# A change to a kernel

A Trainium2 kernel in Tile. Each change is traced through the code before it is run; then its result is given, and at the end why.

## The inputs

From the reference program:

~~~python
D_MODEL = 1024
BATCH = 1
SEQ = 256
DEPTH = 2
N_EVEN = (DEPTH + 1) // 2
N_ODD = DEPTH // 2
HEAD_DIM = 64
CONV_W = 3
A_W = D_MODEL // 2
B_W = D_MODEL - A_W
POOL_WINDOWS = (2, 4, 8, 16)
N_POOL = len(POOL_WINDOWS)
POOL_G = B_W // N_POOL
EV_IN_W = 3 * A_W + B_W
MIX_W = A_W + B_W
H_FOX = D_MODEL // (2 * HEAD_DIM)
H_MOBA = D_MODEL // (2 * HEAD_DIM)
H_ATT = H_FOX + H_MOBA
ATT_W = H_ATT * HEAD_DIM
OD_IN_W = 3 * ATT_W + H_FOX
ATTN_SCALE = HEAD_DIM ** -0.5
FOX_Q_BLOCK = 128
MOBA_BLOCK = 256
MOBA_TOPK = 3
MOBA_Q_CHUNK = 32
T5_BUCKETS = 32
T5_MAX_DIST = 128
FORGET_BIAS_INIT = 2.0
D_FF = 2816
RMS_EPS = 1e-6
kernel_name = "hybrid_conv_pool_fox_moba_trunk"
_drawn_inputs = setup_inputs
def setup_inputs(seed: int = 0) -> dict:
    key = jax.random.key(seed)
    ks = jax.random.split(key, 17)
    f32 = jnp.float32
    def nrm(k, shape, scale):
        return jax.random.normal(k, shape, f32) * scale
    out_scale = (2 * DEPTH) ** -0.5
    return {
        "x": nrm(ks[0], (BATCH, SEQ, D_MODEL), 1.0),
        "mix_norm_g": 1.0 + nrm(ks[1], (DEPTH, D_MODEL), 0.05),
        "ffn_norm_g": 1.0 + nrm(ks[2], (DEPTH, D_MODEL), 0.05),
        "final_norm_g": 1.0 + nrm(ks[3], (D_MODEL,), 0.05),
        "ev_w_in": nrm(ks[4], (N_EVEN, D_MODEL, EV_IN_W), D_MODEL ** -0.5),
        "ev_conv_w": nrm(ks[5], (N_EVEN, CONV_W, A_W), CONV_W ** -0.5),
        "ev_pool_w": nrm(ks[6], (N_EVEN, N_POOL, POOL_G, POOL_G), POOL_G ** -0.5),
        "ev_pool_scale": 1.0 + nrm(ks[7], (N_EVEN, B_W), 0.1),
        "ev_w_out": nrm(ks[8], (N_EVEN, MIX_W, D_MODEL), MIX_W ** -0.5 * out_scale),
        "od_w_in": nrm(ks[9], (N_ODD, D_MODEL, OD_IN_W), D_MODEL ** -0.5),
        "od_b_f": FORGET_BIAS_INIT + nrm(ks[10], (N_ODD, H_FOX), 0.5),
        "od_w_out": nrm(ks[11], (N_ODD, ATT_W, D_MODEL), ATT_W ** -0.5 * out_scale),
        "rel_bias": nrm(ks[12], (T5_BUCKETS, H_MOBA), 0.5),
        "ffn_w_in": nrm(ks[13], (DEPTH, D_MODEL, 2 * D_FF), D_MODEL ** -0.5),
        "ffn_conv_w": nrm(ks[14], (DEPTH, CONV_W, D_FF), CONV_W ** -0.5),
        "ffn_conv_b": nrm(ks[15], (DEPTH, D_FF), 0.02),
        "ffn_w_out": nrm(ks[16], (DEPTH, D_FF, D_MODEL), D_FF ** -0.5 * out_scale),
    }
def setup_inputs(seed=0):
    import zlib
    import numpy as np
    out = dict(_drawn_inputs(seed))
    spreads = {}
    factors = {'od_b_f': 20.175, 'ffn_conv_b': 7.556}
    for name, (base, spread) in spreads.items():
        noise = np.random.default_rng([zlib.crc32(name.encode()), seed]).standard_normal(out[name].shape)
        drawn = base * np.exp(spread * noise) if base else spread * noise
        out[name] = jnp.asarray(drawn.astype(out[name].dtype))
    for name, factor in factors.items():
        out[name] = (out[name] * factor).astype(out[name].dtype)
    return out
~~~

## The kernel

This version passes the check below.

~~~python
import math
from contextlib import ExitStack
import numpy as np
import concourse.bass as bass
import concourse.tile as tile
from concourse import mybir
from concourse.masks import make_identity
from concourse._compat import with_exitstack
F32 = mybir.dt.float32
F32R = mybir.dt.float32r
AF = mybir.ActivationFunctionType
ALU = mybir.AluOpType
PSUM = bass.MemoryType.PSUM
DRAM = bass.MemoryType.DRAM
P = 128
T = 256
D = 1024
NK = D // P
DFF = 2816
NF = DFF // P
NG = 4
GROUPS = (0, 2, 3, 1)
WINDOWS = (2, 4, 8, 16)
PAD = 16
NH = 8
NPAIR = 8
HD = 64
EPS = 1e-6
BIG = 1e30
LAG = 4
PRIO = 200
ORDERED = {mybir.EngineType.PE}
WARM = 4
BLK = 1024
STAGED = 8
SPLIT = 7
LOOK = 6
TAIL = 3
LEAD = 8
FIRST = LEAD + T + 512
V_MIX, V_FFN, V_FIN, V_EC, V_PS, V_FC, V_FB = 0, 16, 32, 40, 52, 56, 188
V_N = 232
@with_exitstack
def trunk(ctx, tc, a, out):
    nc = tc.nc
    pool = lambda name, bufs, **k: ctx.enter_context(tc.tile_pool(name=name, bufs=bufs, **k))
    ctx.enter_context(tc.manual_schedule(engines=ORDERED))
    const = pool("const", 1)
    stg = pool("stg", STAGED)
    wgt = pool("wgt", SPLIT)
    hgp = pool("hgp", 1)
    nrm = pool("nrm", 2)
    drp = pool("drp", 1, space=DRAM)
    psA = pool("psA", 4, space=PSUM)
    psB = pool("psB", 4, space=PSUM)
    order = [4, 5, 6, 7, 0, 1, 2, 3]
    ffn_steps = []
    for f in range(NF):
        ffn_steps.append(("in", f))
        if f >= LAG:
            ffn_steps.append(("out", f - LAG))
    last_steps = ffn_steps + [("out", f) for f in range(NF - LAG, NF - TAIL)]
    ffn_steps += [("out", f) for f in range(NF - LAG, NF - 2)]
    blocks = []
    def block(key, src):
        blocks.append((key, src))
    def even_in_blocks(j, kinds="xy"):
        for kind in kinds:
            for q in range(2):
                block(("e" + kind, j, q), a["ev_in"][GROUPS[j], "xy".index(kind), :, q * BLK:(q + 1) * BLK])
    def even_out_block(j):
        block(("eo", j), a["ev_out"][GROUPS[j % NG] + j // NG * NG])
    even_in_blocks(1)
    even_in_blocks(2)
    even_out_block(0)
    even_in_blocks(3, "x")
    even_out_block(NG)
    even_in_blocks(3, "y")
    for j in range(1, NG):
        even_out_block(j)
        even_out_block(j + NG)
    def ffn_blocks(l):
        steps, n = ((ffn_steps, 2), (last_steps, TAIL))[l]
        for kind, f in steps:
            if kind == "in":
                block(("fu", l, f), a["ff_in"][l, f, :, :BLK])
                block(("fg", l, f), a["ff_in"][l, f, :, BLK:])
            else:
                block(("fo", l, f), a["ff_out"][l, f])
        for f in range(NF - n, NF):
            block(("fo", l, f), a["ff_out"][l, f])
    ffn_blocks(0)
    def value_blocks(n):
        for q in range(4):
            block(("v", n, q), a["od_v"][n, :, q * BLK:(q + 1) * BLK])
    def query_key_blocks(p):
        block(("q", p), a["od_qk"][p, :, :BLK])
        block(("k", p), a["od_qk"][p, :, BLK:])
    value_blocks(0)
    query_key_blocks(order[0])
    value_blocks(1)
    for p in order[1:]:
        query_key_blocks(p)
    for p in order:
        block(("oo", p), a["od_out"][p])
    ffn_blocks(1)
    done = {}
    state = {"next": 0, "used": -1}
    def block_tiles(i):
        return (stg.tile([P, BLK], F32, tag="st", name=f"st{i}"),
                wgt.tile([P, BLK], F32R, tag="hi", name=f"hi{i}"),
                wgt.tile([P, BLK], F32R, tag="lo", name=f"lo{i}"))
    def cut(st, hi, lo, s, e):
        nc.scalar.copy(hi[:, s:e], st[:, s:e])
        nc.vector.tensor_sub(lo[:, s:e], st[:, s:e], hi.bitcast(F32)[:, s:e])
    def emit_block(i):
        key, src = blocks[i]
        st, hi, lo = block_tiles(i)
        piece = 512 if i < 2 else BLK
        for s in range(0, BLK, piece):
            nc.sync.dma_start(st[:, s:s + piece], src[:, s:s + piece])
            cut(st, hi, lo, s, s + piece)
        done[key] = (hi, lo)
    def small_block(pool_, src, name):
        cols = src.shape[-1]
        st = pool_.tile([P, cols], F32, name=name + "s")
        hi = pool_.tile([P, cols], F32R, name=name + "h")
        lo = pool_.tile([P, cols], F32R, name=name + "l")
        nc.sync.dma_start(st, src)
        cut(st, hi, lo, 0, cols)
        return hi, lo
    def ahead(n=LOOK):
        while state["next"] < min(state["used"] + 1 + n, len(blocks)):
            emit_block(state["next"])
            state["next"] += 1
    def weights(key):
        state["used"] = max(state["used"], place[key])
        ahead(0)
        return done.pop(key)
    place = {b[0]: i for i, b in enumerate(blocks)}
    dummy = const.tile([P, T], F32, name="dummy")
    nc.vector.memset(dummy, 0.0)
    pw_ = psA.tile([P, 512], F32, tag="ps", name="pwarm")
    for _ in range(WARM):
        nc.tensor.matmul(pw_[:, :T], dummy[:, :P], dummy, start=True, stop=True)
    vec = const.tile([P, V_N], F32, name="vec")
    ident = const.tile([P, P], F32, name="ident")
    make_identity(nc, ident)
    ones = const.tile([P, 1], F32, name="ones")
    nc.vector.memset(ones, 1.0)
    mhalf = const.tile([P, 2], F32, name="mhalf")
    nc.vector.memset(mhalf, -0.5)
    h = const.tile([P, NK, T], F32, name="h")
    def col(i):
        return vec[:, i:i + 1]
    def new_hg():
        t = hgp.tile([P, NK, 2, T], F32R, tag="hg", name="hg")
        return t[:, :, 0, :], t[:, :, 1, :], t
    def scaled_h(hg, b, g0):
        for k in (2 * b, 2 * b + 1):
            scaled_chunk(hg, k, g0)
    def scaled_chunk(hg, k, g0):
        g = col(g0 + k)
        nc.scalar.activation(hg[0][:, k, :], h[:, k, :], AF.Copy, scale=g)
        nc.vector.scalar_tensor_tensor(hg[1][:, k, :], h[:, k, :], g, hg[0].bitcast(F32)[:, k, :],
                                       op0=ALU.mult, op1=ALU.subtract)
    hg = new_hg()
    warm = const.tile([P, 1], F32, name="warm")
    nc.scalar.activation(warm, ones, AF.Square)
    class Stats:
        def __init__(self):
            self.sum = None
        def feed(self, b, h=h):
            sq = nrm.tile([P, 2, T], F32, tag="sq", name="sq")
            nc.scalar.activation(sq, h[:, 2 * b:2 * b + 2, :], AF.Square)
            if self.sum is None:
                self.sum = sq
            else:
                s = nrm.tile([P, 2, T], F32, tag="sqs", name="sqs")
                nc.gpsimd.tensor_add(s, self.sum, sq)
                self.sum = s
        def columns(self, ps):
            tot = nrm.tile([P, T], F32, tag="tot", name="tot", bufs=1)
            nc.gpsimd.tensor_add(tot, self.sum[:, 0, :], self.sum[:, 1, :])
            self.p = ps.tile([P, 512], F32, tag="ps", name="pst")
            for i in range(2):
                nc.tensor.matmul(self.p[:, i:i + 1], tot[:, i * P:(i + 1) * P], ones, start=True, stop=True)
            self.rcol = rstd(self.p)
            return self.rcol
        def rows(self):
            for i in range(2):
                nc.tensor.transpose(self.p[:, 256 + i * P:256 + (i + 1) * P],
                                    self.rcol[:, i:i + 1].to_broadcast([P, P]), ident)
            rrow = nrm.tile([P, T], F32, tag="rrow", name="rrow")
            nc.scalar.copy(rrow, self.p[:, 256:512])
            return rrow
    def rstd(p):
        var = nrm.tile([P, 2], F32, tag="var", name="var")
        nc.vector.tensor_scalar(var, p[:, 0:2], 1.0 / D, EPS, op0=ALU.mult, op1=ALU.add)
        rcol = nrm.tile([P, 2], F32, tag="rcol", name="rcol")
        nc.gpsimd.tensor_tensor(rcol, var, mhalf, op=ALU.pow)
        return rcol
    fs = ExitStack()
    fst = fs.enter_context(tc.tile_pool(name="fst", bufs=1))
    first = fst.tile([P, NK, FIRST], F32, name="first")
    w0h, w0l = ([wgt.tile([P, 2, 512], F32R, tag=t, name=f"{t}{m}_0") for m in range(4)] for t in ("hi", "lo"))
    x0 = first[:, :, LEAD:LEAD + T]
    w0 = first[:, :, LEAD + T:]
    resid = {"t": x0}
    rc = const.tile([P, PAD], F32, name="rc")
    for k in range(NK):
        for s, e in ((0, LEAD + T), (LEAD + T, FIRST)) if k == 0 else ((0, FIRST),):
            nc.sync.dma_start(first[:, k, s:e], a["first"][k, :, s:e])
    st = Stats()
    with tc.manual_schedule(engines={mybir.EngineType.Activation, mybir.EngineType.DVE}):
        for k in range(NK):
            g = first[:, k, 0:1]
            nc.scalar.activation(hg[0][:, k, :], x0[:, k, :], AF.Copy, scale=g)
            wh, wl = (t[k // 2][:, k % 2, :] for t in (w0h, w0l))
            if k == 0:
                nc.vector.tensor_copy(wh, w0[:, k, :])
            else:
                nc.scalar.copy(wh, w0[:, k, :])
            nc.vector.scalar_tensor_tensor(hg[1][:, k, :], x0[:, k, :], g, hg[0].bitcast(F32)[:, k, :],
                                           op0=ALU.mult, op1=ALU.subtract)
            nc.vector.tensor_sub(wl, w0[:, k, :], w0h[k // 2].bitcast(F32)[:, k % 2, :])
        for b in range(4):
            st.feed(b, x0)
    ahead(6)
    nc.sync.dma_start(vec, a["vec"])
    nc.sync.dma_start(rc, a["rcnt"])
    def mm3(o, wh, wl, xh, xl, start, stop, skip=False):
        nc.tensor.matmul(o, wh, xh, start=start, stop=False, skip_group_check=skip)
        nc.tensor.matmul(o, wh, xl, start=False, stop=False, skip_group_check=skip)
        nc.tensor.matmul(o, wl, xh, start=False, stop=stop, skip_group_check=skip)
    def in_chunk(o, w, hg, between=None):
        for k in range(NK):
            if k == NK // 2 and between is not None:
                between()
            s = k * P
            mm3(o, w[0][:, s:s + P], w[1][:, s:s + P], hg[0][:, k, :], hg[1][:, k, :], k == 0, k == NK - 1)
    def in_pair(z, at, hg, between=None):
        for k in range(NK):
            if k == NK // 2 and between is not None:
                between()
            for c in range(2):
                wh, wl = at(k, c)
                mm3(z[:, c, :], wh, wl, hg[0][:, k, :], hg[1][:, k, :], k == 0 and c == 0, k == NK - 1, skip=True)
    def in_halves(z, w, k, x, first=False, last=False):
        wh, wl = (t[:, k * P:(k + 1) * P] for t in w)
        nc.tensor.matmul(z, wh, x[:, k], start=first, stop=False, skip_group_check=True)
        nc.tensor.matmul(z[:, 1, :], wl, x[:, k, 0, :], start=False, stop=last, skip_group_check=True)
    def split(pool_, src, scale, name, bufs=None, between=None):
        kw = {} if bufs is None else {"bufs": bufs}
        hi = pool_.tile([P, T], F32R, tag=name + "h", name=name + "h", **kw)
        lo = pool_.tile([P, T], F32R, tag=name + "l", name=name + "l", **kw)
        if scale is None:
            nc.scalar.copy(hi, src)
        else:
            nc.scalar.activation(hi, src, AF.Copy, scale=scale)
        if between is not None:
            between()
        if scale is None:
            nc.vector.tensor_sub(lo, src, hi.bitcast(F32))
        else:
            nc.vector.scalar_tensor_tensor(lo, src, scale, hi.bitcast(F32), op0=ALU.mult, op1=ALU.subtract)
        return hi, lo
    class Acc:
        def __init__(self, ps):
            self.t = [ps.tile([P, 2, T], F32, tag="ps", name=f"acc{b}") for b in range(4)]
            self.first = [True] * NK
        def add(self, dc, w, y, last):
            o = self.t[dc // 2][:, dc % 2, :]
            s = dc * P
            mm3(o, w[0][:, s:s + P], w[1][:, s:s + P], y[0], y[1],
                self.first[dc] and dc % 2 == 0, last, skip=True)
            self.first[dc] = False
        def add_all(self, w, y):
            for dc in range(NK):
                self.add(dc, w, y, False)
    class TokenAcc:
        def __init__(self, ps):
            self.t = [[ps.tile([P, 512], F32, tag="ps", name=f"ta{i}{n}") for n in range(2)] for i in range(2)]
            for k in range(NK):
                for i in range(2):
                    nc.tensor.matmul(self.t[i][k // 4][:, (k % 4) * P:(k % 4 + 1) * P], h[:, k, i * P:(i + 1) * P],
                                     ident, is_transpose=True, start=k % 4 == 0, stop=False, skip_group_check=True)
        def add(self, i, n, w, y, last):
            s = slice(n * 512, (n + 1) * 512)
            yh, yl = (x[:, i * P:(i + 1) * P] for x in y)
            mm3(self.t[i][n], yh, yl, w[0][:, s], w[1][:, s], False, last, skip=True)
        def add_all(self, w, y):
            for i in range(2):
                for n in range(2):
                    self.add(i, n, w, y, False)
    def close(acc, tail, b, between=None):
        for dc in (2 * b, 2 * b + 1):
            if dc % 2 and between is not None:
                between()
            for i, (w, y) in enumerate(tail):
                acc.add(dc, w, y, i == len(tail) - 1)
        c = slice(2 * b, 2 * b + 2)
        nc.vector.tensor_add(h[:, c, :], acc.t[b], resid["t"][:, c, :])
    def boundary(acc, tail, g0):
        st = Stats()
        hg = new_hg()
        with tc.high_priority(offset=PRIO):
            for b in range(4):
                close(acc, tail, b)
                scaled_h(hg, b, g0)
        for b in range(4):
            st.feed(b)
        ahead()
        return st, hg
    def conv_a(t, u, w0, bias=None):
        if bias is None:
            nc.scalar.activation(t, u, AF.Copy, scale=col(w0 + 2))
        else:
            nc.scalar.activation(t, u, AF.Identity, scale=col(w0 + 2), bias=bias)
    def conv_b(t, u, w0):
        nc.vector.scalar_tensor_tensor(t[:, 1:], u[:, :T - 1], col(w0 + 1), t[:, 1:], op0=ALU.mult, op1=ALU.add)
        nc.vector.scalar_tensor_tensor(t[:, 2:], u[:, :T - 2], col(w0), t[:, 2:], op0=ALU.mult, op1=ALU.add)
    with tc.tile_pool(name="ev", bufs=2) as ev, tc.tile_pool(name="evc", bufs=1) as evc:
        n_lv = sum(i + 2 for i in range(NG))
        lv = evc.tile([P, n_lv, PAD + T], F32, name="lv")
        nc.gpsimd.memset(lv[:, :, 0:PAD], 0.0)
        ya, yb, pooled = {}, {}, {}
        def pool_sums(j, z):
            j = GROUPS[j]
            at = sum(i + 2 for i in range(j))
            nc.vector.tensor_mul(lv[:, at, PAD:], z, rrow)
            for i in range(j + 1):
                s = 1 << i
                nc.gpsimd.tensor_add(lv[:, at + i + 1, PAD:], lv[:, at + i, PAD:], lv[:, at + i, PAD - s:PAD + T - s])
        def pool_less(j):
            j = GROUPS[j]
            at = sum(i + 2 for i in range(j))
            us, cur = lv[:, at, PAD:], at + j + 1
            w = WINDOWS[j]
            pp = ev.tile([P, T], F32, tag="pp", name="pp")
            nc.vector.scalar_tensor_tensor(pp[:, w - 1:], lv[:, cur, PAD + w - 1:], 1.0 / w, us[:, w - 1:],
                                           op0=ALU.mult, op1=ALU.subtract)
            nc.vector.tensor_mul(pp[:, :w - 1], lv[:, cur, PAD:PAD + w - 1], rc[:, :w - 1])
            nc.vector.tensor_sub(pp[:, :w - 1], pp[:, :w - 1], us[:, :w - 1])
            pooled[GROUPS.index(j)] = split(ev, pp, None, "pp_", bufs=3)
        def pool_map(j):
            zp = psA.tile([P, 2, T], F32, tag="ps", name="zp")
            ph = pooled.pop(j)
            g = GROUPS[j]
            mm3(zp[:, 0, :], pwb[0][:, g * P:(g + 1) * P], pwb[1][:, g * P:(g + 1) * P], ph[0], ph[1], True, True)
            yb[j] = split(ev, zp[:, 0, :], col(V_PS + g), "yb", bufs=4)
        def conv_half(j, zx, zy):
            cv = ev.tile([P, T], F32, tag="cv", name="cv")
            nc.vector.tensor_mul(cv, zx[:, 1, :], rrow2)
            nc.vector.tensor_mul(cv, zy[:, 0, :], cv)
            t = ev.tile([P, T], F32, tag="t", name="t")
            conv_a(t, cv, V_EC + 3 * GROUPS[j])
            gb = ev.tile([P, T], F32, tag="gb", name="gb")
            nc.vector.tensor_mul(gb, zy[:, 1, :], rrow)
            conv_b(t, cv, V_EC + 3 * GROUPS[j])
            y = ev.tile([P, T], F32, tag="y", name="y")
            nc.vector.tensor_mul(y, t, gb)
            ya[j] = split(ev, y, None, "ya", bufs=4)
        def even_add(j):
            acc.add_all(weights(("eo", j)), ya[j] if j < NG else yb[j - NG])
            ahead()
        rows_box = []
        def even_in(kind, j, between=None):
            z = (psB if j == 1 else psA).tile([P, 2, T], F32, tag="ps", name="z" + kind)
            w = [weights(("e" + kind, j, q)) for q in range(2)]
            def at(k, c):
                b = (k % 4) * 256 + c * P
                return w[k // 4][0][:, b:b + P], w[k // 4][1][:, b:b + P]
            in_pair(z, at, hg, between)
            return z
        zx0, zy0 = (psA.tile([P, 2, T], F32, tag="ps", name="z" + kind) for kind in "xy")
        for k in range(NK):
            products = [(w, x, c) for c in range(4) for w, x in ((w0h, 0), (w0h, 1), (w0l, 0))]
            if k == 0:
                products = [(w, x, c) for w, x in ((w0h, 0), (w0h, 1), (w0l, 0)) for c in range(4)]
            for n, (w, x, c) in enumerate(products):
                nc.tensor.matmul((zx0, zy0)[c // 2][:, c % 2, :], w[k // 2][:, k % 2, c * P:(c + 1) * P], hg[x][:, k, :],
                                 start=k == 0 and w is w0h and x == 0 and c % 2 == 0,
                                 stop=k == NK - 1 and w is w0l, skip_group_check=True)
        pwb = small_block(evc, a["ev_pw"], "pw")
        zx = even_in("x", 1)
        st.columns(psB)
        zy = even_in("y", 1, lambda: rows_box.append(st.rows()))
        rrow = rows_box[0]
        rrow2 = evc.tile([P, T], F32, name="rrow2")
        nc.vector.tensor_mul(rrow2, rrow, rrow)
        pool_sums(0, zx0[:, 0, :])
        conv_half(0, zx0, zy0)
        pool_less(0)
        pool_sums(1, zx[:, 0, :])
        ahead()
        conv_half(1, zx, zy)
        pool_less(1)
        ahead()
        zx = even_in("x", 2)
        pool_sums(2, zx[:, 0, :])
        ahead()
        zy = even_in("y", 2)
        conv_half(2, zx, zy)
        pool_less(2)
        pool_map(0)
        acc = Acc(psB)
        ahead()
        even_add(0)
        pool_map(1)
        zx = even_in("x", 3)
        pool_sums(3, zx[:, 0, :])
        ahead()
        even_add(NG)
        pool_map(2)
        zy = even_in("y", 3)
        conv_half(3, zx, zy)
        pool_less(3)
        ahead()
        even_add(1)
        even_add(NG + 1)
        pool_map(3)
        even_add(2)
        even_add(NG + 2)
        tail = [(weights(("eo", NG - 1)), ya[NG - 1]), (weights(("eo", 2 * NG - 1)), yb[NG - 1])]
        st, hg = boundary(acc, tail, V_FFN)
    resid["t"] = h
    fs.close()
    def ffn(l, st, hg, ps_z, ps_acc, kind_acc, end, aside=None):
        with tc.tile_pool(name=f"ff{l}", bufs=2) as fp:
            acc = None
            ready = {}
            rrow = None
            early = []
            def new_z():
                return [ps_z.tile([P, 2, T], F32, tag="ps", name=f"z{c}") for c in "ug"]
            def added(z):
                zs = fp.tile([P, 2, T], F32, tag="zs", name="zs", bufs=3)
                zb = fp.tile([P, 2, T], F32, tag="zb", name="zb")
                for c in range(2):
                    nc.scalar.copy(zb[:, c, :], z[c][:, 1, :])
                    nc.vector.tensor_add(zs[:, c, :], z[c][:, 0, :], zb[:, c, :])
                return zs
            def gate(f, zs):
                nc.vector.tensor_mul(zs, zs, rrow[:, None, :].to_broadcast([P, 2, T]))
                t = fp.tile([P, T], F32, tag="t", name="t")
                conv_a(t, zs[:, 0, :], V_FC + (l * NF + f) * 3, bias=col(V_FB + l * NF + f))
                conv_b(t, zs[:, 0, :], V_FC + (l * NF + f) * 3)
                s = fp.tile([P, T], F32, tag="s", name="s")
                nc.scalar.activation(s, t, AF.Silu)
                y = fp.tile([P, T], F32, tag="y", name="y")
                nc.vector.tensor_mul(y, s, zs[:, 1, :])
                ready[f] = split(fp, y, None, "y_", bufs=LAG + 2)
            steps, n = ((ffn_steps, 2), (last_steps, TAIL))[l]
            for kind, f in steps:
                if kind == "out":
                    if acc is None:
                        acc = kind_acc(ps_acc)
                    acc.add_all(weights(("fo", l, f)), ready.pop(f))
                    ahead()
                    continue
                wu, wg = weights(("fu", l, f)), weights(("fg", l, f))
                z = new_z()
                if f == 0:
                    for k in range(NK):
                        for c in range(2):
                            in_halves(z[c], (wu, wg)[c], k, hg[2], k == 0, k == NK - 1)
                    early = added(z)
                    ahead()
                    continue
                for c in range(2):
                    for k in range(NK):
                        in_halves(z[c], (wu, wg)[c], k, hg[2], k == 0, k == NK - 1)
                    if f == 1 and c == 0:
                        st.columns(ps_acc)
                    if f == 2 and c == 0:
                        rrow = st.rows()
                        for b in range(2):
                            gate(b, (early, zs)[b])
                zs = added(z)
                if f >= 2:
                    gate(f, zs)
                ahead()
                if aside is not None and f == 2:
                    aside(ps_acc)
            tail = [(weights(("fo", l, k)), ready.pop(k)) for k in range(NF - n, NF)]
            return end(acc, tail)
    rowd = drp.tile([NH, 384], F32, name="rowd")
    def t5_rows(ps):
        relb = const.tile([32, NH], F32, name="relb")
        nc.gpsimd.dma_start(relb, a["rel_bias"])
        hot = nrm.tile([P, T], F32, tag="tot", name="hot", bufs=1)
        nc.gpsimd.dma_start(hot[:32, :], a["hot"])
        prow = ps.tile([P, 512], F32, tag="ps", name="prow")
        nc.tensor.matmul(prow[:NH, :T], relb, hot[:32, :], start=True, stop=True)
        row = nrm.tile([P, 2, T], F32, tag="sq", name="row")
        row = row.rearrange("p a b -> p (a b)")[:NH, :384]
        nc.gpsimd.memset(row[:, :P - 1], BIG)
        nc.vector.tensor_copy(row[:, P - 1:383], prow[:NH, :T])
        nc.gpsimd.memset(row[:, 383:], BIG)
        nc.gpsimd.dma_start(rowd, row)
    st, hg = ffn(0, st, hg, psA, psB, Acc, lambda acc, tail: boundary(acc, tail, V_MIX + NK), t5_rows)
    with tc.tile_pool(name="od", bufs=2) as od, tc.tile_pool(name="odc", bufs=1) as odc:
        bf = odc.tile([NH, 1], F32, name="bf")
        nc.gpsimd.dma_start(bf, a["od_b_f"])
        va = [odc.tile([P, D], F32, name=f"va{i}") for i in range(2)]
        def values(n):
            pv = [psA.tile([P, 512], F32, tag="ps", name=f"pv{i}") for i in range(2)]
            for q in range(4):
                w = weights(("v", n, q))
                for kk in range(2):
                    k = q * 2 + kk
                    for i in range(2):
                        xh, xl = (x[:, k, i * P:(i + 1) * P] for x in hg[:2])
                        wh, wl = (x[:, kk * 512:(kk + 1) * 512] for x in w)
                        nc.tensor.matmul(pv[i], xh, wh, start=k == 0, stop=False)
                        nc.tensor.matmul(pv[i], xh, wl, start=False, stop=False)
                        nc.tensor.matmul(pv[i], xl, wh, start=False, stop=k == NK - 1)
                    if n == 0 and k == 6:
                        st.columns(psA)
                ahead()
            for i in range(2):
                nc.scalar.activation(va[i][:, n * 512:(n + 1) * 512], pv[i], AF.Copy, scale=st.rcol[:, i:i + 1])
        values(0)
        wf = small_block(odc, a["od_f"], "wf")
        pf = psA.tile([P, 512], F32, tag="ps", name="pf")
        for k in range(NK):
            mm3(pf[:NH, :T], wf[0][:, k * NH:(k + 1) * NH], wf[1][:, k * NH:(k + 1) * NH],
                hg[0][:, k, :], hg[1][:, k, :], k == 0, k == NK - 1)
        rrow = st.rows()
        rq = odc.tile([P, T], F32, name="rq")
        nc.vector.tensor_scalar(rq, rrow, -(HD ** -0.5), None, op0=ALU.mult)
        xg = odc.tile([NH, T], F32, name="xg")
        nc.vector.tensor_mul(xg, pf[:NH, :T], rrow[:NH, :])
        nc.vector.tensor_scalar(xg, xg, bf, None, op0=ALU.add)
        ab = odc.tile([NH, T], F32, name="ab")
        nc.vector.scalar_tensor_tensor(ab, xg, -1.0, xg, op0=ALU.mult, op1=ALU.max)
        nc.scalar.activation(ab, ab, AF.Exp, scale=-1.0)
        nc.scalar.activation(ab, ab, AF.Ln, bias=1.0)
        fc = odc.tile([NH, 2, P + T], F32, name="fc")
        nc.gpsimd.memset(fc[:, :, :P], 0.0)
        nc.vector.scalar_tensor_tensor(fc[:, 0, P:], xg, 0.0, ab, op0=ALU.min, op1=ALU.subtract)
        cur = 0
        for i in range(8):
            s = 1 << i
            nc.gpsimd.tensor_add(fc[:, 1 - cur, P:], fc[:, cur, P:], fc[:, cur, P - s:P + T - s])
            cur = 1 - cur
        fd = drp.tile([NH, T], F32, name="fd")
        nc.gpsimd.dma_start(fd, fc[:, cur, P:])
        fq = odc.tile([P, 2 * NH], F32, name="fq")
        def f_columns():
            pq = psA.tile([P, 512], F32, tag="ps", name="pq")
            for i in range(2):
                nc.tensor.transpose(pq[:, i * NH:(i + 1) * NH], fc[:, cur, P + i * P:P + (i + 1) * P],
                                    ident[:NH, :NH])
            nc.vector.tensor_copy(fq, pq[:, :2 * NH])
        def pair_bias(p):
            b = od.tile([P, 2, T], F32, tag="bias", name="bias", bufs=3)
            if p < 4:
                s = fd[:, :]
                src = bass.AP(tensor=s.tensor, offset=s.offset + 2 * p * T, ap=[[0, P], [T, 2], [1, T]])
            else:
                s = rowd[:, :]
                src = bass.AP(tensor=s.tensor, offset=s.offset + (2 * p - NH) * 384, ap=[[1, P], [384, 2], [1, T]])
            nc.gpsimd.dma_start(b, src)
            return b
        def fox_bias(hh, fbh):
            nb = od.tile([P, 384], F32, tag="nb", name="nb")
            nc.gpsimd.tensor_scalar(nb[:, :T], fbh, fq[:, NH + hh:NH + hh + 1], None, op0=ALU.subtract)
            nc.gpsimd.tensor_scalar(nb[:, T:], fbh[:, :P], fq[:, hh:hh + 1], None, op0=ALU.subtract)
            nc.gpsimd.affine_select(nb[:, P:].rearrange("p (a b) -> p a b", a=2),
                                    nb[:, P:].rearrange("p (a b) -> p a b", a=2),
                                    pattern=[[0, 2], [-1, P]], compare_op=ALU.is_ge, fill=BIG, base=0,
                                    channel_multiplier=1)
            return nb[:, :T], nb[:, T:]
        def bias_of(p):
            b = pair_bias(p)
            if p < 4:
                return [fox_bias(2 * p + s, b[:, s, :]) for s in range(2)]
            return [(b[:, s, ::-1], b[:, s, P - 1::-1]) for s in range(2)]
        def scores(qs, ks, bias):
            pr2 = []
            sums = []
            ps = [psB.tile([P, 512], F32, tag="ps", name=f"ps_s{s}") for s in range(2)]
            for q, e in ((slice(P, T), slice(0, T)), (slice(0, P), slice(T, T + P))):
                for n, (x, y) in enumerate(((0, 0), (0, 1), (1, 0))):
                    for s in range(2):
                        r = slice(s * HD, (s + 1) * HD)
                        nc.tensor.matmul(ps[s][:, e], qs[x][r, q], ks[y][r, :e.stop - e.start], start=n == 0, stop=n == 2)
            for s in range(2):
                n1, n0 = bias[s]
                lg = od.tile([P, 384], F32, tag="lg", name="lg")
                mx = od.tile([P, 2], F32, tag="mx", name="mx")
                nc.vector.tensor_tensor_reduce(lg[:, :T], ps[s][:, :T], n1, 1.0, 3e38, op0=ALU.add, op1=ALU.min,
                                               accum_out=mx[:, 0:1])
                nc.vector.tensor_tensor_reduce(lg[:, T:], ps[s][:, T:T + P], n0, 1.0, 3e38, op0=ALU.add, op1=ALU.min,
                                               accum_out=mx[:, 1:2])
                sm = od.tile([P, 2], F32, tag="sm", name="sm")
                pr = od.tile([P, 384], F32, tag="pr", name="pr", bufs=4)
                nc.scalar.activation(pr[:, :T], lg[:, :T], AF.Exp, scale=-1.0, bias=mx[:, 0:1], accum_out=sm[:, 0:1])
                nc.scalar.activation(pr[:, T:], lg[:, T:], AF.Exp, scale=-1.0, bias=mx[:, 1:2], accum_out=sm[:, 1:2])
                sums.append(sm)
                pr2.append(pr)
            for sm, pr in zip(sums, pr2):
                rs = od.tile([P, 2], F32, tag="rs", name="rs")
                nc.vector.reciprocal(rs, sm)
                nc.vector.tensor_scalar(pr[:, :T], pr[:, :T], rs[:, 0:1], None, op0=ALU.mult)
                nc.vector.tensor_scalar(pr[:, T:], pr[:, T:], rs[:, 1:2], None, op0=ALU.mult)
            return pr2
        def turn(pr2):
            out2 = []
            for pr in pr2:
                pt = psB.tile([P, 512], F32, tag="ps", name="ps_t")
                nc.tensor.transpose(pt[:, 0:P], pr[:, T:], ident)
                nc.tensor.transpose(pt[:, P:2 * P], pr[:, 0:P], ident)
                nc.tensor.transpose(pt[:, 2 * P:3 * P], pr[:, P:2 * P], ident)
                ptb = od.tile([P, 384], F32, tag="ptb", name="ptb")
                nc.scalar.copy(ptb, pt[:, :384])
                out2.append(ptb)
            return out2
        def mix(p, ptbs):
            po = psB.tile([P, 512], F32, tag="ps", name="po")
            for s, ptb in enumerate(ptbs):
                hh = 2 * p + s
                o = po[s * HD:(s + 1) * HD]
                nc.tensor.matmul(o[:, :T], va[0][:, hh * HD:(hh + 1) * HD], ptb[:, :T], start=True, stop=False)
                nc.tensor.matmul(o[:, P:T], va[1][:, hh * HD:(hh + 1) * HD], ptb[:, T:], start=False, stop=True)
            ready[p] = split(od, po[:, :T], None, "yo", bufs=8)
        ready = {}
        def queries(p, between=None):
            z = psA.tile([P, 512], F32, tag="ps", name="zq")
            in_chunk(z[:, :T], weights(("q", p)), hg, between)
            qf = od.tile([P, T], F32, tag="qf", name="qf")
            nc.vector.tensor_mul(qf, z[:, :T], rq)
            ahead()
            return split(od, qf, None, "qs")
        def keys(p, between=None):
            z = psA.tile([P, 512], F32, tag="ps", name="zk")
            in_chunk(z[:, :T], weights(("k", p)), hg, between)
            kf = od.tile([P, T], F32, tag="kf", name="kf")
            nc.vector.tensor_mul(kf, z[:, :T], rrow)
            ahead()
            return split(od, kf, None, "ks")
        qs, ks, pr, pb, turned = {}, {}, {}, {}, {}
        def score(i):
            pr[i] = scores(qs.pop(i), ks.pop(i), pb.pop(i))
        def turn_at(i):
            if i >= 0:
                turned[i] = turn(pr.pop(i))
        def mix_at(i):
            if i >= 0:
                mix(order[i], turned.pop(i))
        for i, p in enumerate(order):
            pb[i] = bias_of(p)
            qs[i] = queries(p, lambda: turn_at(i - 2))
            if i >= 1:
                score(i - 1)
            ks[i] = keys(p, lambda: mix_at(i - 2))
            if i == 0:
                values(1)
            if i == 2:
                f_columns()
        acc = Acc(psA)
        def odd_add(i):
            acc.add_all(weights(("oo", order[i])), ready[order[i]])
        odd_add(0)
        turn_at(NPAIR - 2)
        score(NPAIR - 1)
        odd_add(1)
        mix_at(NPAIR - 2)
        odd_add(2)
        turn_at(NPAIR - 1)
        odd_add(3)
        mix_at(NPAIR - 1)
        odd_add(4)
        odd_add(5)
        tail = [(weights(("oo", p)), ready[p]) for p in order[-2:]]
        st, hg = boundary(acc, tail, V_FFN + NK)
    def final(acc, tail):
        with tc.tile_pool(name="fin", bufs=1) as fin:
            gb = fin.tile([P, D], F32, name="gb")
            gsrc = a["gfin"]
            nc.gpsimd.dma_start(gb, bass.AP(tensor=gsrc.tensor, offset=gsrc.offset, ap=[[0, P], [1, D]]))
            sums = fin.tile([P, 2, 2], F32, name="sums")
            junk = fin.tile([P, 512], F32, name="junk")
            hg_ = fin.tile([P, 2, 512], F32, name="hg_")
            o = fin.tile([P, 2, D], F32, name="o")
            var = fin.tile([P, 2], F32, name="var")
            rcol = fin.tile([P, 2], F32, name="rcol")
            def products(i, n):
                for m, (w, y) in enumerate(tail):
                    acc.add(i, n, w, y, m == len(tail) - 1)
                nc.scalar.activation(junk, acc.t[i][n], AF.Square, accum_out=sums[:, i, n:n + 1])
                if n == 0:
                    nc.vector.tensor_mul(hg_[:, i, :], acc.t[i][0], gb[:, :512])
                    nc.vector.tensor_scalar(var[:, i:i + 1], sums[:, i, 0:1], 1.0 / D, EPS, op0=ALU.mult, op1=ALU.add)
            def send(i, queue):
                r, v = rcol[:, i:i + 1], var[:, i:i + 1]
                nc.vector.scalar_tensor_tensor(v, sums[:, i, 1:2], 1.0 / D, v, op0=ALU.mult, op1=ALU.add)
                nc.gpsimd.tensor_tensor(r, v, mhalf[:, 0:1], op=ALU.pow)
                nc.vector.scalar_tensor_tensor(o[:, i, 512:], acc.t[i][1], r, gb[:, 512:], op0=ALU.mult, op1=ALU.mult)
                nc.scalar.activation(o[:, i, :512], hg_[:, i, :], AF.Copy, scale=r)
                queue.dma_start(out[i, :, :512], o[:, i, :512])
                nc.sync.dma_start(out[i, :, 512:], o[:, i, 512:])
            products(0, 0)
            products(0, 1)
            products(1, 0)
            send(0, nc.sync)
            products(1, 1)
            send(1, nc.scalar)
    def ordered_final(acc, tail):
        with tc.manual_schedule(engines={mybir.EngineType.Activation, mybir.EngineType.DVE}):
            final(acc, tail)
    ffn(1, st, hg, psB, psA, TokenAcc, ordered_final)
def _t5_bucket():
    dist = np.arange(T)
    exact = 16
    d = np.maximum(dist, 1).astype(np.float32)
    lg = exact + (np.log(d / np.float32(exact)) / np.float32(math.log(128 / exact)) * np.float32(16)).astype(np.int32)
    return np.where(dist < exact, dist, np.minimum(lg, 31))
def _layout(i):
    def chunks(w):
        k, f = w.shape
        return w.reshape(k // P, P, f // P, P).transpose(2, 1, 0, 3).reshape(f // P, P, k)
    def cols(v):
        return v.reshape(-1, P).T
    a = {}
    fcw = i["ffn_conv_w"].reshape(2, 3, NF, P).transpose(3, 0, 2, 1).reshape(P, -1)
    ecw = i["ev_conv_w"][0].reshape(3, NG, P).transpose(2, 1, 0).reshape(P, -1)
    a["vec"] = np.concatenate([cols(i["mix_norm_g"]), cols(i["ffn_norm_g"]), cols(i["final_norm_g"]), ecw,
                               cols(i["ev_pool_scale"][0]), fcw, cols(i["ffn_conv_b"])], axis=1)
    e = chunks(i["ev_w_in"][0])
    e = np.stack([e[12:16], e[4:8], e[8:12], e[0:4]]).reshape(4, NG, P, NK, P)
    f = np.zeros((NK, P, FIRST), np.float32)
    f[:, :, 0] = i["mix_norm_g"][0].reshape(NK, P)
    f[:, :, LEAD:LEAD + T] = i["x"][0].T.reshape(NK, P, T)
    f[:, :, LEAD + T:] = e[:, GROUPS[0]].transpose(2, 1, 0, 3).reshape(NK, P, 4 * P)
    a["first"] = f
    a["ev_in"] = e.reshape(2, 2, NG, P, NK, P).transpose(2, 0, 3, 4, 1, 5).reshape(NG, 2, P, 2 * D)
    a["ev_pw"] = i["ev_pool_w"][0].transpose(1, 0, 2).reshape(P, NG * P)
    a["ev_out"] = i["ev_w_out"][0].reshape(NK, P, D)
    ff = []
    for l in range(2):
        c = chunks(i["ffn_w_in"][l])
        ff.append(np.concatenate([c[:NF], c[NF:]], axis=2))
    a["gfin"] = i["final_norm_g"].reshape(1, D)
    a["ff_in"] = np.stack(ff)
    a["ff_out"] = i["ffn_w_out"].reshape(2, NF, P, D)
    w = i["od_w_in"][0]
    c = chunks(w[:, :2 * D])
    a["od_qk"] = np.concatenate([c[:NK], c[NK:]], axis=2)
    a["od_v"] = w[:, 2 * D:3 * D].reshape(NK, P, 2, 512).transpose(2, 1, 0, 3).reshape(2, P, NK * 512)
    a["od_f"] = w[:, 3 * D:].reshape(NK, P, NH).transpose(1, 0, 2).reshape(P, NK * NH)
    a["od_out"] = i["od_w_out"][0].reshape(NK, P, D)
    a["od_b_f"] = i["od_b_f"].reshape(NH, 1)
    a["rel_bias"] = i["rel_bias"]
    hot = np.zeros((32, T), np.float32)
    hot[_t5_bucket(), np.arange(T)] = -1.0
    a["hot"] = hot
    a["rcnt"] = np.broadcast_to((1.0 / np.arange(1, PAD + 1)).astype(np.float32), (P, PAD))
    return a
def kernel(**inputs):
    import concourse.bacc as _bacc
    from concourse.bass_utils import run_bass_kernel_spmd as _run
    inputs = {k: np.asarray(v) for k, v in inputs.items()}
    nc = _bacc.Bacc("TRN2", target_bir_lowering=False, num_devices=1)
    arrays, aps = {}, {}
    for name, v in _layout(inputs).items():
        v = np.ascontiguousarray(v)
        arrays[f"in_{name}"] = v
        aps[name] = nc.dram_tensor(f"in_{name}", v.shape, mybir.dt.from_np(v.dtype), kind="ExternalInput").ap()
    out = nc.dram_tensor("out", (2, P, D), F32, kind="ExternalOutput").ap()
    with tile.TileContext(nc) as tc:
        trunk(tc, aps, out)
    r = _run(nc, [arrays], core_ids=[0])
    return np.asarray(r.results[0]["out"]).reshape(1, T, D)
~~~

## The check

Each version is built for the chip and then run in the instruction-level simulator with its race detector on. The run must end, and the outputs must be finite and agree with the reference within bounds. A version can fail by a data race, a semaphore race, a deadlock, NaN or inf, wrong values, a read of memory that it has not written, or a refusal by the build. The simulator fills memory that was never written with NaN and refuses most reads of bytes that still belong to an earlier tile. Tile gives a tile its slot at its first write; tiles of one tag take their slots in the order in which the code first writes them, while other ready work may be reordered; a deadlock over slots is found when the kernel is built. The race detector takes semaphore waits and drains, with what follows from them, as order. Queue order serves between TensorE's matmuls and transposes, except in the row-tile case below; on another engine it does not order a compute instruction's write after an earlier compute instruction's read, whatever the distance. It also counts as data races, when nothing orders them, two engines on one PSUM bank and 32-partition quadrant, reads included; two matmuls from different row tiles of one tiling mode into one bank and quadrant; and two Pool instructions in which different Q7 cores both read or both write the same 16 partitions, the cores being counted from each operand's start partition. A wait on an engine's compute instruction covers its earlier compute instructions. Most reads of SBUF or PSUM bytes last written under another tensor's name are refused, padding included.

## Change 1, to the kernel above

~~~diff
--- before.py
+++ after.py
@@ -250,6 +250,28 @@
         wh, wl = (t[:, k * P:(k + 1) * P] for t in w)
         nc.tensor.matmul(z, wh, x[:, k], start=first, stop=False, skip_group_check=True)
         nc.tensor.matmul(z[:, 1, :], wl, x[:, k, 0, :], start=False, stop=last, skip_group_check=True)
+    ROWS = (slice(0, P // 2), slice(P // 2, P))
+    held = {}
+    def row_mm(bank, half, o, w, x, start, stop):
+        ins = nc.tensor.matmul(o, w[ROWS[half]], x[ROWS[half]], start=start, stop=stop, skip_group_check=True).ins
+        last = held.get(id(bank), (None, half))
+        if last[1] != half:
+            tc.add_manual_dep(ins, last[0].name, mybir.DependencyInfo(mybir.DependencyClass.Sync, mybir.DependencyReason.DATA),
+                              reason="row halves share the bank")
+        held[id(bank)] = (ins, half, bank)
+    def in_rows(zs, ws, x, first, last):
+        for k in range(NK):
+            for lo in (0, 1):
+                for half, (z, w) in enumerate(zip(zs, ws)):
+                    wk = w[lo][:, k * P:(k + 1) * P]
+                    if lo:
+                        row_mm(z, half, z[:, 1, :], wk, x[:, k, 0, :], False, last and k == NK - 1)
+                    else:
+                        row_mm(z, half, z, wk, x[:, k], first and k == 0, False)
+    def mm3_rows(banks, os, ss, ms, start):
+        for n, (i, j) in enumerate(((0, 0), (0, 1), (1, 0))):
+            for half in range(2):
+                row_mm(banks[half], half, os[half], ss[half][i], ms[half][j], start[half] and n == 0, False)
     def split(pool_, src, scale, name, bufs=None, between=None):
         kw = {} if bufs is None else {"bufs": bufs}
         hi = pool_.tile([P, T], F32R, tag=name + "h", name=name + "h", **kw)
@@ -278,6 +300,15 @@
         def add_all(self, w, y):
             for dc in range(NK):
                 self.add(dc, w, y, False)
+        UNITS = 8
+        def add_rows(self, w, y, units):
+            for u in units:
+                dcs = [u // 4 + 2 * ((u + v) % 4) for v in (0, 2)]
+                mm3_rows([self.t[dc // 2] for dc in dcs], [self.t[dc // 2][:, dc % 2, :] for dc in dcs],
+                         [[x[:, dc * P:(dc + 1) * P] for x in w] for dc in dcs], (y, y),
+                         [self.first[dc] and dc % 2 == 0 for dc in dcs])
+                for dc in dcs:
+                    self.first[dc] = False
     class TokenAcc:
         def __init__(self, ps):
             self.t = [[ps.tile([P, 512], F32, tag="ps", name=f"ta{i}{n}") for n in range(2)] for i in range(2)]
@@ -289,10 +320,13 @@
             s = slice(n * 512, (n + 1) * 512)
             yh, yl = (x[:, i * P:(i + 1) * P] for x in y)
             mm3(self.t[i][n], yh, yl, w[0][:, s], w[1][:, s], False, last, skip=True)
-        def add_all(self, w, y):
-            for i in range(2):
-                for n in range(2):
-                    self.add(i, n, w, y, False)
+        UNITS = 4
+        def add_rows(self, w, y, units):
+            at = [divmod((u + v) % 4, 2) for u in units for v in (0, 2)]
+            for pair in zip(at[::2], at[1::2]):
+                ts = [self.t[i][n] for i, n in pair]
+                mm3_rows(ts, ts, [[x[:, i * P:(i + 1) * P] for x in y] for i, n in pair],
+                         [[x[:, n * 512:(n + 1) * 512] for x in w] for i, n in pair], (False, False))
     def close(acc, tail, b, between=None):
         for dc in (2 * b, 2 * b + 1):
             if dc % 2 and between is not None:
@@ -452,15 +486,30 @@
                 nc.vector.tensor_mul(y, s, zs[:, 1, :])
                 ready[f] = split(fp, y, None, "y_", bufs=LAG + 2)
             steps, n = ((ffn_steps, 2), (last_steps, TAIL))[l]
+            def out_step(f, between=None):
+                nonlocal acc
+                if acc is None:
+                    acc = kind_acc(ps_acc)
+                w, y, n = weights(("fo", l, f)), ready.pop(f), acc.UNITS
+                acc.add_rows(w, y, range(n // 2))
+                if between is not None:
+                    between()
+                acc.add_rows(w, y, range(n // 2, n))
+                ahead()
             for kind, f in steps:
                 if kind == "out":
-                    if acc is None:
-                        acc = kind_acc(ps_acc)
-                    acc.add_all(weights(("fo", l, f)), ready.pop(f))
-                    ahead()
+                    if f >= NF - LAG:
+                        out_step(f)
                     continue
                 wu, wg = weights(("fu", l, f)), weights(("fg", l, f))
                 z = new_z()
+                if f >= LAG:
+                    in_rows(z, (wu, wg), hg[2], True, False)
+                    def rest():
+                        in_rows(z[::-1], (wg, wu), hg[2], False, True)
+                        gate(f, added(z))
+                    out_step(f - LAG, rest)
+                    continue
                 if f == 0:
                     for k in range(NK):
                         for c in range(2):
~~~

### Trace

1. The hunks, in order.
   - Hunk 1 adds `ROWS` (partitions 0-63 and 64-127), the dict `held`, `row_mm` (a 64-row matmul plus a manual edge), `in_rows` (two z banks) and `mm3_rows` (two accumulator banks).
   - Hunk 2 gives `Acc` `UNITS = 8` and `add_rows` over four banks. `add_all` stays.
   - Hunk 3 replaces `TokenAcc.add_all` by `add_rows` with `UNITS = 4`.
   - Hunk 4 adds `out_step`, reduces the "out" branch to `f >= NF - LAG`, and for `f >= LAG` interleaves the "in" and "out" steps. Tags `hi`, `lo`, `ps`, `zs`, `zb`, `y_` are touched; no pool grows.

2. Operands of `row_mm`. `w[ROWS[half]]` is [64, 128] F32R and `x[ROWS[half]]` is [64, 2, 256], [64, 256] or [64, 512]. Both operands start at partition 0 or both at 64. The output is 128 partitions by at most 512 fp32, one 2 KiB bank. The Trainium skill's tensor engine page takes the row tile from the SBUF start partition, with 64 among the allowed starts. `scores` already runs F32R with K = 64 at both starts. The operands are legal.

3. Arithmetic of `in_rows`, f = 4. The first call has zs = (u, g), ws = (wu, wg). k = 0, lo = 0: half 0 writes u with wu rows 0-63, start True; half 1 writes g with wg rows 64-127, start True. lo = 1: `z[:, 1, :]` gets the lo weights times x hi, start False. Through k = 7, u holds the sum over lower rows and g over upper rows. `rest` calls with `z[::-1]` and `(wg, wu)`: half 0 writes g with wg, half 1 writes u with wu, start False throughout. Each bank therefore gets both halves of the contraction, as `in_halves` did, and start clears each bank only once.

4. Arithmetic of `Acc.add_rows`. `dcs = u // 4 + 2 * ((u + v) % 4)`:
   - u = 0: [0, 4]; u = 1: [2, 6]; u = 2: [4, 0]; u = 3: [6, 2].
   - u = 4: [1, 5]; u = 5: [3, 7]; u = 6: [5, 1]; u = 7: [7, 3].
   Every dc appears once in each position, so it gets both row halves. Start is True only for dc 0, 4, 2, 6 at n = 0 of the first step, which are the first matmuls into banks 0, 2, 1, 3. The odd dc come at u = 4 and later, find their bits clear and overwrite. At u = 6 dc 5 and dc 1 add. `first` is then False, so `close` adds. The products are hi·hi, hi·lo, lo·hi, as in `mm3`.

5. `TokenAcc.add_rows`: u = 0 gives (0,0),(1,0); u = 1 gives (0,1),(1,1); u = 2 and u = 3 swap the pairs. `ss` is y at token block i, `ms` is w at columns n. Start is False on top of the transposes of h, which set their bits as fp32 transposes. All four banks get both halves.

6. Could two row tiles meet in one bank? Within one trip half 0 and half 1 go to different banks: u and g, or banks 0 and 2, or 1 and 3. The switches are guarded by `if last[1] != half`, which adds an edge of class Sync from the new matmul to the last one in that bank. Run for bank 0: u = 0 ends with half 0; u = 2 writes dc 0 with half 1, so an edge; u = 4 writes dc 1 with half 0, edge; u = 6 writes dc 1 with half 1, edge; the next step's u = 0 writes half 0, edge. Bank 2 runs the opposite sequence with the same edges. For z, the first matmul of `rest` on g sees held half 1, and on u sees held half 0; both get edges. Later matmuls of the same half sit behind the waiting one in the queue, and the wait covers earlier TensorE instructions.

7. Is the edge's direction right? The documented form is `add_manual_dep(from_inst, to_inst.name, ...)`, and the sibling `issue_after` adds edges "to `ins` from each instruction" that follows. The dependent comes first and the predecessor's name second, as written here. The class is Sync, not NoSync, so a semaphore wait on TensorE's own earlier completion is asked for. That wait points backwards in an ordered queue, so it cannot block for ever.

8. Does `id(bank)` identify a bank safely? The stored tuple includes `bank`, so the object lives on and its id cannot be reused. `z[::-1]` and `self.t[...]` return the same objects. Does keeping the objects hold the PSUM slot? `st.p` is likewise held by `st` while `Acc(psB)` takes all four slots, so slots do not follow Python lifetime.

9. A new tile in an old slot has no `held` entry, so no manual edge. z of f = 6 takes the slots of f = 4. Its first matmul waits for the ScalarE copy and VectorE add in `added`, and those waited on the last matmuls of both halves. The order follows through the readers.

10. Row mode beside full mode in one bank: TokenAcc's transposes come before, and the `mm3` of `close` and `products` after. These are different tiling modes, whereas the stated conflict is between row tiles of one mode; queue order serves between TensorE instructions otherwise.

11. Weight slots. Blocks run fu f, fg f, fo f-4. `ahead()` now runs once per trip, after fo. With fo at index i, blocks through i + 6 are emitted; block i + 6 needs no more than that the blocks up to i - 1 free their slots, and the final matmul of i - 1, fg, stands in `rest`, already traced. The next trip uses i + 1 to i + 3, all emitted. After f = 3, `ahead()` reaches fg 3 + 6, which includes fu 4, fg 4, fo 0. The slot order makes no cycle.

12. Coverage of the steps. In steps 4 to 21 emit outs 0 to 17; the loop's "out" entries below 18 are skipped. For l = 0, outs 18 and 19 run through `out_step` and 20, 21 form the tail. For l = 1, out 18 runs and 19 to 21 form the tail. `out_step`'s `n` is local, `acc` is nonlocal, and `rest` is called before f or z change. No output group is lost or doubled.

13. `y_` has six slots: `gate(f)` takes the slot of f - 6, whose out step was in trip f - 2. `pst` and `prow` are read before `acc` is first written at f = 4, as their readers stand at f = 1 and 2. From f = 2 on, `zs` is consumed by `gate` in the same trip. No slot waits on later work.

14. Forecast. The arithmetic covers both halves once, and the slots stay in order. The riskiest access is a half switch within a bank, such as dc 0 at u = 2, closed by `if last[1] != half:` with its Sync edge. The remaining doubt is whether a same-engine Sync edge really becomes a wait; if not, a bank conflict would follow. The printed lines point to a pass.

Verdict before the run: it passes the check (chance of passing: 77 in 100).

### Result

The version failed with a data race.

~~~text
PsumBankConflict: PSUM bank conflict (core 0): PE WRITE(acc2_1453) and the earlier PE WRITE(acc2_1453) both use PSUM bank 6, partitions 0-31, and nothing orders them: the earlier instruction is PE instruction #767 and engine PE is only synchronized with PE instructions through #697. PSUM collision: two Tensor Engine matmuls from different row tiles (stationary operands at SBUF partitions 64 and 0, tiling mode 64x128) write the same PSUM bank quadrant (partitions 0-127 and 0-127) without ordering. The PE array runs different row tiles of one tiling mode concurrently; on trn2 this is NRT error 1004 (PSUM_COLLISION) at 4 or more fp32 columns per matmul and silently wrong sums at 1-2 columns.
Prior Instruction I-1460 :  PE Matmult out=[dt.float32@acc2_1453_set:[[512, 128], [1, 256]]] in=[dt.float32r@y_h_1277_set+16384:[[256, 64], [1, 256]], dt.float32r@lo30_1331_set+66048:[[1024, 64], [1, 128]]] start_tensor_calc=False stop_tensor_calc=False tile_size=(64, 128) tile_position=(64, 0) 
Current Instruction I-1467 :  PE Matmult out=[dt.float32@acc2_1453_set:[[512, 128], [1, 256]]] in=[dt.float32r@y_h_1277_set:[[256, 64], [1, 256]], dt.float32r@hi30_1330_set+512:[[1024, 64], [1, 128]]] start_tensor_calc=False stop_tensor_calc=False tile_size=(64, 128) tile_position=(0, 0) 
~~~

## Trying a fix

Both writes go to `acc2`, the bank of dc 4 and 5. The earlier one, I-1460, is at partition 64 and uses `lo30`: dc 4 as half 1, third product of u = 0. Six matmuls of u = 1 follow; I-1467 is dc 4 as half 0, first product of u = 2. `row_mm` does request a Sync edge between exactly these, the first half switch in an accumulator bank. Yet PE is synchronized with itself only through #697, so the edge supplied no wait. Every switch in `Acc`, `TokenAcc` and z rests on that edge. A repair needs a wait through another engine. A VectorE read of the last output before each switch supplies it in `row_mm`, which serves all callers.

~~~diff
--- before.py
+++ after.py
@@ -254,10 +254,9 @@
     held = {}
     def row_mm(bank, half, o, w, x, start, stop):
-        ins = nc.tensor.matmul(o, w[ROWS[half]], x[ROWS[half]], start=start, stop=stop, skip_group_check=True).ins
-        last = held.get(id(bank), (None, half))
-        if last[1] != half:
-            tc.add_manual_dep(ins, last[0].name, mybir.DependencyInfo(mybir.DependencyClass.Sync, mybir.DependencyReason.DATA),
-                              reason="row halves share the bank")
-        held[id(bank)] = (ins, half, bank)
+        last = held.get(id(bank))
+        if last is not None and last[0] != half:
+            nc.vector.tensor_copy(warm, last[1][:, 0:1])
+        nc.tensor.matmul(o, w[ROWS[half]], x[ROWS[half]], start=start, stop=stop, skip_group_check=True)
+        held[id(bank)] = (half, o, bank)
     def in_rows(zs, ws, x, first, last):
         for k in range(NK):
~~~

The copy must wait for the other half's last matmul, and the next matmul in that bank must wait for the copy, also at disjoint columns, because Tile serializes two engines on one bank. At every switch the saved output is two-dimensional and written. `warm` is never read and costs no new space. The main risk is a refusal of a read inside an open accumulation group; a smaller one is a further conflict that the first hid. Chance of passing: 76 in 100.

The patched version passed the check.

The run confirms that a VectorE read before each half switch supplies the missing order; the patched version was not run on a chip. It cures the fault and keeps the row pairing. "A repair needs a wait through another engine" is too strong: the rule is also met by a separate PSUM tile for each row tile. That would need another layout here, since `psA` and `psB` hold all eight banks and doubled accumulators would leave none for z. The second copy of each pair repeats order, since the first wait already covers the other bank's earlier matmul.

## Why change 1 failed

The deciding rule is in the scheduling layer's notes and the check: two TensorE instructions get queue order only, which is insufficient across row tiles. Before the change `Acc.add_all`, `TokenAcc.add_all` and `in_halves` wrote these banks with full-height matmuls, so queue order was enough. Why the manual edge gave no wait rests on code that is not printed.

On a chip the matter is unclear. The Trainium skill's PSUM page requires software synchronization here and measured error 1004. Its tensor engine page has matmuls start and end in program order, and three same-half matmuls separate this pair, so an actual overlap is doubtful (not run).

The trace in hindsight. Step 7 went wrong: "The class is Sync, not NoSync, so a semaphore wait on TensorE's own earlier completion is asked for." Asking was taken as receiving. Step 6 relied on the same wait with "the wait covers earlier TensorE instructions". No printed line shows a wait between PE instructions. The scheduling notes advise a separate PSUM tile for each row tile; `add_rows` puts both halves into one tile. Their queue-order rule, applied to step 6's own bank table, would have named the switch at u = 2.

Step 7's reading of the edge's direction also rested on argument names and an analogy with `issue_after`; nothing printed settles it. Step 14 called the half switch closed by that edge, which is false; it named the bank conflict as the remaining doubt but ranked it below a pass. Its example, dc 0 at u = 2, is issued just after dc 4, which fails first. The arithmetic of steps 3, 4 and 5 holds: the patched version keeps it and passes.

To carry over. When a change lets two TensorE row tiles write one PSUM tile, do not count a manual same-engine edge as a wait. Look for a wait that is shown to be emitted, such as one through another engine's read of the bank, or for separate PSUM tiles per row tile.
